# Turning each attention head's normalised output on the Vector engine instead of the Tensor engine, with the side-step schedule and handshakes reworked

A Trainium2 kernel in raw Bass, reviewed for correctness before it was run.

## The reference

~~~python
import math
import jax, jax.numpy as jnp
from jax import lax
import numpy as np
D_MODEL = 2048
BATCH = 1
SEQ = 256
DEPTH = 1
CHUNK = 64
Q_BLOCK = 128
MIX_WIDTH = D_MODEL
DIFF_HEADS = 4
DIFF_QK_DIM = 128
DIFF_V_DIM = 2 * DIFF_QK_DIM
DIFF_WIDTH = DIFF_HEADS * DIFF_V_DIM
GMLP_CHUNK = 128
GMLP_GROUPS = 8
GMLP_GROUP_DIM = 128
GMLP_WIDTH = GMLP_GROUPS * GMLP_GROUP_DIM
IN_DIM = 3 * DIFF_HEADS * 2 * DIFF_QK_DIM // 2 * 2 // 2 * 1 + 0
IN_DIM = 2 * (DIFF_HEADS * 2 * DIFF_QK_DIM) + DIFF_WIDTH + 2 * GMLP_WIDTH
NUM_BUCKETS = 32
MAX_DISTANCE = 128
FFN_HIDDEN = ((8 * D_MODEL // 3 + 255) // 256) * 256
PLE_DIM = 256
EPS = 1e-6
NEG_INF = -1e30
def rms_norm(x, g):
    x32 = x.astype(jnp.float32)
    y = x32 * lax.rsqrt(jnp.mean(x32 * x32, axis=-1, keepdims=True) + EPS)
    return (y * g.astype(jnp.float32)).astype(x.dtype)
def layer_norm(x, g, b):
    x32 = x.astype(jnp.float32)
    mu = jnp.mean(x32, axis=-1, keepdims=True)
    xc = x32 - mu
    y = xc * lax.rsqrt(jnp.mean(xc * xc, axis=-1, keepdims=True) + EPS)
    return (y * g.astype(jnp.float32) + b.astype(jnp.float32)).astype(x.dtype)
def t5_bucket(rel):
    half = NUM_BUCKETS // 2
    max_exact = half // 2
    ret = jnp.where(rel > 0, half, 0)
    n = jnp.abs(rel)
    nf = jnp.maximum(n, 1).astype(jnp.float32)
    large = max_exact + (jnp.log(nf / max_exact) / math.log(MAX_DISTANCE / max_exact)
                         * (half - max_exact)).astype(jnp.int32)
    large = jnp.minimum(large, half - 1)
    return ret + jnp.where(n < max_exact, n, large)
def diff_attention(q, k, v, lam, rel_bias):
    seq = q.shape[1]
    scale = DIFF_QK_DIM ** -0.5
    outs = []
    for blk in range(seq // Q_BLOCK):
        q0, q1 = blk * Q_BLOCK, (blk + 1) * Q_BLOCK
        qb, kb, vb = q[:, q0:q1], k[:, :q1], v[:, :q1]
        qpos = jnp.arange(q0, q1, dtype=jnp.int32)
        kpos = jnp.arange(q1, dtype=jnp.int32)
        logits = jnp.einsum('bqhmd,bkhmd->bhmqk', qb, kb).astype(jnp.float32) * scale
        bias = rel_bias[t5_bucket(kpos[None, :] - qpos[:, None])]
        bias = jnp.transpose(bias, (2, 0, 1)).astype(jnp.float32)
        mask = (kpos[None, :] // CHUNK) <= (qpos[:, None] // CHUNK)
        logits = jnp.where(mask, logits + bias[None, :, None], NEG_INF)
        probs = jax.nn.softmax(logits, axis=-1)
        attn = probs[:, :, 0] - lam * probs[:, :, 1]
        outs.append(jnp.einsum('bhqk,bkhe->bqhe', attn.astype(v.dtype), vb))
    return jnp.concatenate(outs, axis=1)
def gmlp_spatial_gate(u, vg, ln_g, ln_b, ws, bs):
    bsz, seq, _ = u.shape
    nb = seq // GMLP_CHUNK
    vn = layer_norm(vg, ln_g, ln_b).reshape(bsz, nb, GMLP_CHUNK, GMLP_GROUPS, GMLP_GROUP_DIM)
    pos = jnp.arange(GMLP_CHUNK)
    mask = (pos[None, :] // CHUNK) <= (pos[:, None] // CHUNK)
    ws_m = jnp.where(mask[None], ws, jnp.zeros_like(ws))
    s = jnp.einsum('gij,bnjgc->bnigc', ws_m, vn) + jnp.transpose(bs)[None, None, :, :, None]
    out = u.reshape(bsz, nb, GMLP_CHUNK, GMLP_GROUPS, GMLP_GROUP_DIM) * s
    return out.reshape(bsz, seq, GMLP_WIDTH)
def first_inputs(seed: int = 0) -> dict:
    key = jax.random.key(seed)
    ks = jax.random.split(key, 24)
    f32 = jnp.float32
    nrm = lambda k, shape, s: jax.random.normal(k, shape, f32) * s
    gain = lambda k, shape: 1.0 + 0.05 * jax.random.normal(k, shape, f32)
    return {
        "x": jax.random.normal(ks[0], (BATCH, SEQ, D_MODEL), f32),
        "p": jax.random.normal(ks[1], (DEPTH, BATCH, SEQ, PLE_DIM), f32),
        "w_in": nrm(ks[2], (DEPTH, D_MODEL, IN_DIM), D_MODEL ** -0.5),
        "w_out": nrm(ks[3], (DEPTH, MIX_WIDTH, D_MODEL), MIX_WIDTH ** -0.5),
        "attn_norm_g": gain(ks[4], (DEPTH, D_MODEL)),
        "ffn_norm_g": gain(ks[5], (DEPTH, D_MODEL)),
        "final_norm_g": gain(ks[6], (D_MODEL,)),
        "lambda_q1": nrm(ks[7], (DEPTH, DIFF_QK_DIM), 0.1),
        "lambda_k1": nrm(ks[8], (DEPTH, DIFF_QK_DIM), 0.1),
        "lambda_q2": nrm(ks[9], (DEPTH, DIFF_QK_DIM), 0.1),
        "lambda_k2": nrm(ks[10], (DEPTH, DIFF_QK_DIM), 0.1),
        "subln_g": gain(ks[11], (DEPTH, DIFF_V_DIM)),
        "rel_bias": nrm(ks[12], (NUM_BUCKETS, DIFF_HEADS), 0.2),
        "gmlp_ln_g": gain(ks[13], (DEPTH, GMLP_WIDTH)),
        "gmlp_ln_b": nrm(ks[14], (DEPTH, GMLP_WIDTH), 0.02),
        "gmlp_ws": nrm(ks[15], (DEPTH, GMLP_GROUPS, GMLP_CHUNK, GMLP_CHUNK), GMLP_CHUNK ** -0.5),
        "gmlp_b": gain(ks[16], (DEPTH, GMLP_GROUPS, GMLP_CHUNK)),
        "ffn_w1": nrm(ks[17], (DEPTH, D_MODEL, FFN_HIDDEN), D_MODEL ** -0.5),
        "ffn_w3": nrm(ks[18], (DEPTH, D_MODEL, FFN_HIDDEN), D_MODEL ** -0.5),
        "ffn_w2": nrm(ks[19], (DEPTH, FFN_HIDDEN, D_MODEL), FFN_HIDDEN ** -0.5),
        "pl_w_up": nrm(ks[20], (DEPTH, PLE_DIM, D_MODEL), PLE_DIM ** -0.5),
        "pl_w_gate": nrm(ks[21], (DEPTH, D_MODEL, D_MODEL), D_MODEL ** -0.5),
    }
def first_block(x, p, w_in, w_out, attn_norm_g, ffn_norm_g, final_norm_g,
              lambda_q1, lambda_k1, lambda_q2, lambda_k2, subln_g, rel_bias,
              gmlp_ln_g, gmlp_ln_b, gmlp_ws, gmlp_b, ffn_w1, ffn_w3, ffn_w2,
              pl_w_up, pl_w_gate):
    bsz, seq, _ = x.shape
    qk_cols = DIFF_HEADS * 2 * DIFF_QK_DIM
    splits = [qk_cols, 2 * qk_cols, 2 * qk_cols + DIFF_WIDTH,
              2 * qk_cols + DIFF_WIDTH + GMLP_WIDTH]
    h = x
    for i in range(DEPTH):
        a = rms_norm(h, attn_norm_g[i])
        z = a @ w_in[i]
        zq, zk, zv, zu, zg = jnp.split(z, splits, axis=-1)
        q = zq.reshape(bsz, seq, DIFF_HEADS, 2, DIFF_QK_DIM)
        k = zk.reshape(bsz, seq, DIFF_HEADS, 2, DIFF_QK_DIM)
        v = zv.reshape(bsz, seq, DIFF_HEADS, DIFF_V_DIM)
        lam_init = 0.8 - 0.6 * math.exp(-0.3 * i)
        lam = (jnp.exp(jnp.sum(lambda_q1[i].astype(jnp.float32) * lambda_k1[i].astype(jnp.float32)))
               - jnp.exp(jnp.sum(lambda_q2[i].astype(jnp.float32) * lambda_k2[i].astype(jnp.float32)))
               + lam_init)
        o_diff = diff_attention(q, k, v, lam, rel_bias)
        o_diff = rms_norm(o_diff, subln_g[i]) * (1.0 - lam_init)
        o_diff = o_diff.reshape(bsz, seq, DIFF_WIDTH)
        o_gmlp = gmlp_spatial_gate(jax.nn.gelu(zu), jax.nn.gelu(zg),
                                   gmlp_ln_g[i], gmlp_ln_b[i], gmlp_ws[i], gmlp_b[i])
        mixed = jnp.concatenate([o_diff.astype(h.dtype), o_gmlp.astype(h.dtype)], axis=-1)
        h = h + mixed @ w_out[i]
        f = rms_norm(h, ffn_norm_g[i])
        h = h + (jax.nn.silu(f @ ffn_w1[i]) * (f @ ffn_w3[i])) @ ffn_w2[i]
        h = h + (p[i] @ pl_w_up[i]) * jax.nn.sigmoid(h @ pl_w_gate[i])
    return rms_norm(h, final_norm_g)
N_META = 16
POOL_WIDTH = D_MODEL
POOL_WINDOWS = (2, 4, 8, 16)
N_POOL_GROUPS = len(POOL_WINDOWS)
POOL_GROUP = POOL_WIDTH // N_POOL_GROUPS
CONV_WIDTH = D_MODEL
CONV_K = 3
N_BRANCHES = 2
FFN_HIDDEN_2 = ((8 * D_MODEL // 3 + 255) // 256) * 256
IN_PROJ_WIDTH = POOL_WIDTH + 3 * CONV_WIDTH + N_BRANCHES * D_MODEL
def rms_norm_2(x, g):
    xf = x.astype(jnp.float32)
    y = xf * lax.rsqrt(jnp.mean(xf * xf, axis=-1, keepdims=True) + EPS)
    return (y * g.astype(jnp.float32)).astype(x.dtype)
def causal_multiscale_pool(u):
    b, l, _ = u.shape
    ug = u.reshape(b, l, N_POOL_GROUPS, POOL_GROUP).astype(jnp.float32)
    c = jnp.concatenate([jnp.zeros((b, 1, N_POOL_GROUPS, POOL_GROUP), jnp.float32),
                         jnp.cumsum(ug, axis=1)], axis=1)
    t1 = jnp.arange(1, l + 1, dtype=jnp.float32)
    outs = []
    for gi, w in enumerate(POOL_WINDOWS):
        cg = c[:, :, gi]
        c_lag = jnp.pad(cg, ((0, 0), (w - 1, 0), (0, 0)))[:, :l]
        win_sum = cg[:, 1:] - c_lag
        count = jnp.minimum(t1, jnp.float32(w))[None, :, None]
        outs.append(win_sum / count - ug[:, :, gi])
    return jnp.stack(outs, axis=2).astype(u.dtype)
def causal_depthwise_conv(v, w):
    l = v.shape[1]
    vp = jnp.pad(v, ((0, 0), (CONV_K - 1, 0), (0, 0)))
    return sum(w[k][None, None, :] * vp[:, k:k + l] for k in range(CONV_K))
def second_inputs(seed: int = 0) -> dict:
    key = jax.random.key(seed)
    ks = jax.random.split(key, 16)
    f32 = jnp.float32
    nrm = lambda k, shape, scale: jax.random.normal(k, shape, f32) * scale
    return {
        "x": nrm(ks[0], (BATCH, SEQ, D_MODEL), 1.0),
        "meta_tokens": nrm(ks[1], (N_META, D_MODEL), 1.0),
        "norm_mix_g": 1.0 + nrm(ks[2], (D_MODEL,), 0.02),
        "w_in": nrm(ks[3], (D_MODEL, IN_PROJ_WIDTH), D_MODEL ** -0.5),
        "b_gate": nrm(ks[4], (N_BRANCHES * D_MODEL,), 0.02),
        "pool_w": nrm(ks[5], (N_POOL_GROUPS, POOL_GROUP, POOL_GROUP), POOL_GROUP ** -0.5),
        "pool_scale": 1.0 + nrm(ks[6], (POOL_WIDTH,), 0.02),
        "conv_w": nrm(ks[7], (CONV_K, CONV_WIDTH), CONV_K ** -0.5),
        "conv_out_w": nrm(ks[8], (CONV_WIDTH, D_MODEL), CONV_WIDTH ** -0.5),
        "w_o": nrm(ks[9], (D_MODEL, D_MODEL), D_MODEL ** -0.5),
        "norm_ffn_g": 1.0 + nrm(ks[10], (D_MODEL,), 0.02),
        "w_gate_up": nrm(ks[11], (D_MODEL, 2 * FFN_HIDDEN_2), D_MODEL ** -0.5),
        "w_down": nrm(ks[12], (FFN_HIDDEN_2, D_MODEL), FFN_HIDDEN_2 ** -0.5),
        "norm_final_g": 1.0 + nrm(ks[13], (D_MODEL,), 0.02),
    }
def second_block(x, meta_tokens, norm_mix_g, w_in, b_gate, pool_w, pool_scale, conv_w,
              conv_out_w, w_o, norm_ffn_g, w_gate_up, w_down, norm_final_g):
    b = x.shape[0]
    meta = jnp.broadcast_to(meta_tokens[None].astype(x.dtype), (b, N_META, D_MODEL))
    h = jnp.concatenate([meta, x], axis=1)
    splits = np.cumsum([POOL_WIDTH, CONV_WIDTH, CONV_WIDTH, CONV_WIDTH, D_MODEL]).tolist()
    for _ in range(DEPTH):
        hn = rms_norm_2(h, norm_mix_g)
        proj = hn @ w_in
        u, gb_in, gc_in, v_in, ga_lin, gbr_lin = jnp.split(proj, splits, axis=-1)
        pooled = causal_multiscale_pool(u)
        y_a = jnp.einsum("blgc,gcd->blgd", pooled, pool_w).reshape(b, -1, POOL_WIDTH)
        y_a = y_a * pool_scale
        y_b = (gb_in * causal_depthwise_conv(gc_in * v_in, conv_w)) @ conv_out_w
        gates = jax.nn.sigmoid(jnp.concatenate([ga_lin, gbr_lin], axis=-1) + b_gate)
        g_a, g_b = jnp.split(gates, 2, axis=-1)
        h = h + (g_a * y_a + g_b * y_b) @ w_o
        hn = rms_norm_2(h, norm_ffn_g)
        gate, up = jnp.split(hn @ w_gate_up, 2, axis=-1)
        h = h + (jax.nn.silu(gate) * up) @ w_down
    out = rms_norm_2(h, norm_final_g)
    return out[:, N_META:]
def setup_inputs(seed=0):
    out = dict(first_inputs(seed))
    for name, value in second_inputs(seed + 1).items():
        if name != "x":
            out[name + "_2"] = value
    return out
def reference(
    x, p, w_in, w_out, attn_norm_g, ffn_norm_g, final_norm_g, lambda_q1, lambda_k1, lambda_q2,
    lambda_k2, subln_g, rel_bias, gmlp_ln_g, gmlp_ln_b, gmlp_ws, gmlp_b, ffn_w1, ffn_w3, ffn_w2,
    pl_w_up, pl_w_gate, meta_tokens_2, norm_mix_g_2, w_in_2, b_gate_2, pool_w_2, pool_scale_2,
    conv_w_2, conv_out_w_2, w_o_2, norm_ffn_g_2, w_gate_up_2, w_down_2, norm_final_g_2,
):
    x = first_block(
        x, p, w_in, w_out, attn_norm_g, ffn_norm_g, final_norm_g, lambda_q1, lambda_k1,
        lambda_q2, lambda_k2, subln_g, rel_bias, gmlp_ln_g, gmlp_ln_b, gmlp_ws, gmlp_b, ffn_w1,
        ffn_w3, ffn_w2, pl_w_up, pl_w_gate,
    )
    return second_block(
        x, meta_tokens_2, norm_mix_g_2, w_in_2, b_gate_2, pool_w_2, pool_scale_2, conv_w_2,
        conv_out_w_2, w_o_2, norm_ffn_g_2, w_gate_up_2, w_down_2, norm_final_g_2,
    )
_drawn_inputs = setup_inputs
def setup_inputs(seed=0):
    import zlib
    import numpy as np
    out = dict(_drawn_inputs(seed))
    spreads = {}
    factors = {'lambda_k1': 2.957,
     'lambda_q2': 2.884,
     'gmlp_ln_b': 7.168,
     'norm_mix_g_2': 2.977,
     'b_gate_2': 8.0,
     'pool_scale_2': 30.933,
     'norm_ffn_g_2': 14.984,
     'norm_final_g_2': 7.719}
    for name, (base, spread) in spreads.items():
        noise = np.random.default_rng([zlib.crc32(name.encode()), seed]).standard_normal(out[name].shape)
        drawn = base * np.exp(spread * noise) if base else spread * noise
        out[name] = __import__('jax').numpy.asarray(drawn.astype(out[name].dtype))
    for name, factor in factors.items():
        out[name] = (out[name] * factor).astype(out[name].dtype)
    return out
~~~

## The kernel before

This version passed the check below.

Parts that the change does not touch are left out, as marked.

~~~python
import math
from contextlib import ExitStack
import numpy as np
import concourse.bass as bass
from concourse import mybir
ALU = mybir.AluOpType
ACT = mybir.ActivationFunctionType
AXX = mybir.AxisListType.X
F32 = mybir.dt.float32
F32R = mybir.dt.float32r
P = 128
D = 2048
T = 256
META = 16
TM = META + T
KT = D // P
GC = 512
MT = GC // P
HID = 5632
HEADS = 4
CHUNK = 64
EPS = 1e-6
QSCALE = 128 ** -0.5
LAM_INIT = 0.8 - 0.6 * math.exp(-0.3 * 0)
NEG = -1e30
LINE = 512
WINDOWS = (2, 4, 8, 16)
WIDEST_FIRST = (3, 2, 1, 0)
VT0 = META - 2
BROW = 576
TOKEN_AT = 16
LOW_AT = 320
TV = TM - VT0
META_RUNS = ((VT0, META), (12, VT0), (8, 12), (0, 8))
RAWS = 4
RING = 4
AHEAD = 3
DVE_COLS = ((0, 256), (256, 768), (768, 1280))
ACT_COLS = ((1280, 1664), (1664, 2048))
# ... lines 40 to 42 left out
X_BANK = (2, 3, 4, 5, 6, 7, 2, 3)
BAND = P + T
# ... lines 45 to 105 left out
PER = {
    "res_ffn": (2, 0, 2, 1), "part": (0, 0, 0, 0), "gate": (0, 0, 1, 0), "up": (0, 1, 1, 1),
    "plgate": (5, 2, 4, 1), "ga": (0, 0, 1, 0), "gbr": (0, 0, 1, 0), "cv": (1, 0, 0, 0),
    "cg": (5, 0, 0, 0), "cb": (0, 1, 1, 1), "cout": (0, 1, 1, 1), "res_ffn2": (3, 0, 2, 1),
    "tpart": (0, 0, 0, 0),
}
MORE = {"res_ffn": 2, "res_ffn2": 2, "part": 1, "res_gate": 1, "gate": 1, "up": 1, "plgate": 3, "ga": 2, "gbr": 1,
        "cg": 1, "cb": 1, "cout": 1, "u2": 2, "cv": 0}
SIDE = {
    ("v", 0): ["keep_x0"], ("v", 1): ["turn_x2"], ("v", 2): ["keep_x1"], ("v", 3): ["turn_x3"], ("v", 4): ["squares0", "keep_x2"],
    ("v", 5): ["squares1", "keep_x3"], ("v", 6): ["squares2"], ("v", 7): ["squares3"], ("v", 8): ["token_rstd"],
    ("v", 9): ["copy_relb", "first_v"], ("v", 10): ["row_rstd"], ("v", 11): ["lines", "row_out"], ("v", 12): ["line_out", "turn_ws"],
    ("v", 13): ["ws_out"], ("v", 15): ["read_bias"], ("qk", 1): ["lambda"], ("qk", 2): ["ws_sums"], ("qk", 3): ["ws_turn0"],
    ("qk", 4): ["ws_turn1"], ("qk", 5): ["ws_turn2"], ("qk", 6): ["mask_bias"], ("qk", 7): ["ws_turn3"], ("qk", 10): ["read_sums"], ("out", 9): ["meta_squares"],
    ("g", 3): ["ws_bias"], ("u", 10): ["spatial0"], ("u", 12): ["spatial1"],
    ("u", 15): ["gate_mix1", "settle"], ("out", 3): ["turn_p"], ("out", 7): ["settle"],
    ("f1_up0", 6): ["first_ffn_rstd"], ("f1_up0", 7): ["settle"],
    ("plup", 2): ["last_residual"], ("plup", 3): ["split_meta"], ("ga", 6): ["double_rstd"], ("ga", 7): ["settle"],
    ("f2_up0", 6): ["ffn_rstd"], ("f2_up0", 7): ["settle"], ("f2_up0", 11): ["load_final_gain"],
}
EACH_TURN = {("f2_up0", 1): 0, ("f2_up0", 4): 1, ("f2_up0", 9): 2, ("f2_up0", 12): 3}
for _head in range(HEADS):
    for _step, _at in (("scores", 0), ("turn", 4), ("pv", 6), ("head_norm", 7), ("turn_out", 10)):
        _n = 1 + 6 * _head + _at
        SIDE.setdefault(("g", _n) if _n < 16 else ("u", _n - 16), []).append((_step, _head))
SIDE[("u", 0)] = ["norm_stats"]
SIDE[("u", 1)].append("norm_root")
SIDE[("u", 5)] = ["norm_scale"]
SIDE.setdefault(("u", 14), []).append("gate_mix0")
EVERY_TURN = {("f2_up1", 0): (0, 248), ("f2_up2", 0): (0, 248), ("conv", 16): (0, P), ("conv", 40): (0, P)}
FIRST_TURN = {("f1_up0", 8): (0, P), ("f1_up0", 9): (1, P), ("f1_up0", 10): (2, P), ("pool", 0): (0, P), ("pool", 1): (1, P),
              ("u", 2): (0, P), ("u", 4): (0, P), ("u", 8): (0, P), ("u", 11): (0, P),
              ("f2_up0", 8): (0, P), ("ga", 8): (0, P), ("conv", 17): (1, P), ("conv", 41): (1, P)}
def steps_of(seg, at, t):
    first = FIRST_TURN.get((seg.name, at)) if t == 0 else None
    return first or EVERY_TURN.get((seg.name, at))
class Tally:
    def __init__(self, sem):
        self.sem, self.n, self.turn, self.per = sem, 0, None, 0
    def mark(self, ins):
        ins.then_inc(self.sem, 1)
        self.n += 1
    def skip(self, k=1):
        self.n += k
    def now(self):
        return self.n if self.turn is None else self.turn * self.per + self.n
def turns_of(eng, seg, tallies, run, lead=0):
    per = [sum(PER.get(kind, (0,) * 4)[i] for kind in seg.kinds) for i in range(4)]
    whole = seg.turns if seg.turns == 1 else min(seg.turns, max(seg.peel, lead))
# ... lines 155 to 159 left out
    elif left > 1:
        start = {i: t.n for i, t in tallies.items()}
        with eng.Fori(whole, seg.turns) as turn:
            for i, t in tallies.items():
                t.turn, t.per, t.n = turn, per[i], start[i] - whole * per[i]
            run(turn, None)
        for i, t in tallies.items():
            moved = t.n - (start[i] - whole * per[i])
            assert moved == per[i], (seg.name, seg.kinds, i, moved, per[i])
            t.turn, t.n = None, start[i] + left * per[i]
def bass_two_blocks(nc, ins, out):
    SEGS, TOTAL = schedule()
    with ExitStack() as ctx:
        def sem(name):
            return ctx.enter_context(nc.semaphore(name))
        def sb(name, shape, dt=F32):
            return ctx.enter_context(nc.sbuf_tensor(name, shape, dt))
        def overlay(**shapes):
            with ExitStack() as own:
                return [own.enter_context(nc.sbuf_tensor(n, s[0], s[1])) if isinstance(s, tuple) else
                        own.enter_context(nc.sbuf_tensor(n, s, F32)) for n, s in shapes.items()]
# ... lines 181 to 185 left out
        A = sb("A", [P, KT, 2 * T], F32R)
        line, _, = overlay(line=[P, LINE], pad_line=[P, 1])
        _, qk = overlay(pad_qk=[P, 8 * BROW], qk=[P, 16, T])
        _, xtok = overlay(pad_x=[P, 8 * BROW], xtok=[P, 2, D])
        B = sb("B", [P, KT, BROW], F32R)
        h = sb("h", [P, KT, T])
        pb_copy = sb("pb_copy", [P, MT, T])
        work = sb("work", [P, MT, T])
        ident = sb("ident", [P, P])
        ones = sb("ones", [P, P])
        r_row = sb("r_row", [P, TM])
        vec2 = sb("vec2", [P, V2N])
        vec1 = sb("vec1", [P, V1K])
        small = sb("small", [P, 64])
        r_fin = sb("r_fin", [P, T])
        sumsq = sb("sumsq", [P, 2, T])
        ln_stats = sb("ln_stats", [P, 24])
        metaT = sb("metaT", [P, KT, META])
        p_in = sb("p_in", [P, 2, T])
        V, U, Gt, bias, wsT, bs_row, probs, probsT = overlay(
            V=[P, 2, 1024], U=[P, 8, T], Gt=[P, 2, 1024], bias=[P, HEADS, T], wsT=[P, 8, P], bs_row=[P, 8, P],
            probs=[P, 2, 3 * P], probsT=[P, 3 * P])
        o_head = work[:, 0:2, :]
        _, relb_in, meta_in, vin1, vin2, relb, onehot, lamv, rb = overlay(
            v_skip=[P, 2048 - 8], relb_in=[32, HEADS], meta_in=[P, 2 * P], vin1=[V1N, P], vin2=[V2N, P], relb=[32, HEADS, 32],
            onehot=[32, LINE], lamv=[P, 4, P], rb=[P, 2, P])
        _, ws_in = overlay(ws_skip=[P, 2 * 1024 + 2048 + 2048 + 1024 + 1024 + 1024], ws_in=[P, 8, P])
        silu_s, UP, _, PT = overlay(silu_s=[P, MT, T], UP=[P, KT, T], pad_pt=[P, 32], PT=([P, 2, 2 * T], F32R))
        G1, G2 = overlay(G1=[P, KT, T], G2=[P, KT, T])
        _, win_a, win_b, win_c = overlay(g1_a=[P, KT * T], win_a=[P, MT, TM], win_b=[P, MT, TM], win_c=[P, MT, TM])
        _, cvv, cvg, cvo = overlay(g1_b=[P, KT * T], cvv=[P, MT, TV], cvg=[P, MT, TV], cvo=[P, MT, T])
        _, HT, gfin_row = overlay(silu_b=[P, MT * T], HT=[P, 2, D], gfin_row=[P, D])
        sb("arena", [P, 10368])
        ps = ctx.enter_context(nc.psum_tensor("ps", [P, 8, 512], F32))
        row_sums = nc.dram_tensor("gate_row_sums", [8, P], F32, kind="Internal").ap()
        skew = nc.dram_tensor("skewed_lines", [HEADS, P, LINE + 1], F32, kind="Internal").ap()
        raw_landed = [sem(f"raw_landed{i}") for i in range(RAWS)]
        hi_ready, lo_ready, pieces_used = sem("hi_ready"), sem("lo_ready"), sem("pieces_used")
        psum_free = sem("psum_free")
        act_ready = sem("act_ready")
        v_step, s_step = sem("v_step"), sem("s_step")
        to_act, to_dve = sem("to_act"), sem("to_dve")
        v_to_pe, s_to_pe, pe_done = sem("v_to_pe"), sem("s_to_pe"), sem("pe_done")
        consts_set, gain_landed = sem("consts_set"), sem("attn_gain_landed")
# ... lines 230 to 243 left out
        NTABLES = 19
# ... lines 245 to 254 left out
        R = r_row[:, META:TM]
        B_high, B_low = B[:, :, 0:T], B[:, :, LOW_AT:LOW_AT + T]
        A_parts, B_parts = (A[:, :, 0:T], A[:, :, T:2 * T]), (B_high, B_low)
        token_parts = B[:, :, TOKEN_AT:TOKEN_AT + T], B[:, :, TOKEN_AT + T:TOKEN_AT + 2 * T]
        meta_low = tiny[:, 0, 0:MT * META].rearrange("p (k t) -> p k t", k=MT)
# ... lines 260 to 266 left out
        def _(sp):
# ... lines 268 to 275 left out
            for seg in SEGS:
                def run(turn, t):
                    done = 0
                    for name, row, col, step in seg.loads if seg.name != "plup" else seg.loads[::2]:
# ... lines 280 to 306 left out
        PLUP = next(s for s in SEGS if s.name == "plup")
        QK = next(s for s in SEGS if s.name == "qk")
# ... lines 309 to 314 left out
        def _(pool):
            pool.memset(ident[:, :], 0.0).then_inc(consts_set, 1)
            pool.memset(ones[:, :], 1.0).then_inc(consts_set, 1)
            pool.wait_ge(consts_set, 2)
# ... lines 319 to 352 left out
            small_loads(3)
        def first_tile(seg, turn, g):
            if seg.kinds == ["gate", "up"]:
                return turn * MT
# ... lines 357 to 361 left out
        def walk(eng, tallies, split, evacuate, side, each_turn, last):
            at = {"split": AHEAD}
            for seg in SEGS:
                def run(turn, t):
# ... lines 366 to 372 left out
                    for g, kind in enumerate(seg.kinds):
                        G = turn * len(seg.kinds) + seg.g0 + g
# ... lines 375 to 400 left out
        def _(act):
# ... lines 402 to 408 left out
            def split(n, slot):
# ... lines 410 to 416 left out
                act.activation(hi[:, slot % RING], raw[:, raw_slot, 2 * (slot % 2):2 * (slot % 2) + 2, :],
                               ACT.Copy).then_inc(hi_ready, 1)
            def turn_landed(n, slot):
                s = slot % (2 * RAWS)
# ... lines 421 to 521 left out
            def rsqrt_start(var, mid, r):
# ... lines 523 to 525 left out
                own.mark(act.activation(mid, var, ACT.Ln))
                wait(own)
                given.mark(act.activation(r, mid, ACT.Exp, scale=-0.5))
            def side(step, G, more):
# ... lines 530 to 536 left out
                elif step in ("squares0", "squares1", "squares2", "squares3"):
                    c = int(step[-1])
                    a, b = c // 2, c % 2
                    own.mark(act.activation(pb_copy[:, :, :], xtok[:, a, b * 1024:(b + 1) * 1024].rearrange("p (k t) -> p k t", k=4),
                                            ACT.Square, accum_out=small[:, 2 + c:3 + c]))
                    wait(own)
                elif step == "token_rstd":
                    more()
# ... lines 545 to 550 left out
                elif step == "line_out":
                    wait(pe_out)
                    pe_in.mark(act.activation(line[:, 0:BAND], ps[:, 7, 0:BAND], ACT.Copy))
                    wait(pe_in)
                    act.dma_start(skew[:, :, :].rearrange("h (r i) c -> (h r) i c", i=4)[:, :, 0:BAND],
                                  line[:, 0:BAND].unsqueeze(1).to_broadcast([P, 4, BAND])).then_inc(skew_written, 16)
# ... lines 557 to 597 left out
                elif step == "turn_p":
                    asked.skip()
                    wait(asked)
                    given.mark(act.activation(PT[:, :, 0:T], p_turned, ACT.Copy))
                elif step == "split_meta":
                    asked.skip()
                    wait(asked)
                    for a, b, hi_at, _ in meta_runs(META):
                        last = act.activation(B[:, :, hi_at:hi_at + b - a], metaT[:, :, a:b], ACT.Copy)
                    given.mark(last)
                elif step == "first_ffn_rstd":
# ... lines 609 to 620 left out
                else:
                    name, hd = step
                    if name == "scores":
                        pe_out.skip()
                        more()
                        log_exp_tables()
                        asked.skip()
                        wait(asked)
                        for blk, (a, b) in enumerate(((0, P), (P, 3 * P))):
                            for m in range(2):
                                c = 2 * blk + m
                                last = act.activation(probs[:, m, a:b], probs[:, m, a:b], ACT.Exp,
                                                      bias=small[:, 12 + c:13 + c], accum_out=small[:, 16 + c:17 + c])
                        given.mark(last)
                    elif name == "turn":
                        pe_out.skip()
                        wait(pe_out)
                        pe_in.mark(act.activation(probsT[:, :], ps[:, 2, 0:3 * P], ACT.Copy))
                    elif name == "pv":
                        pe_out.skip()
                        wait(pe_out)
                        for a in range(2):
                            last = act.activation(o_sq[:, a, :], ps[:, 7, a * T:(a + 1) * T], ACT.Square,
                                                  accum_out=small[:, 26 + a:27 + a])
                        given.mark(last)
                    elif name == "head_norm":
                        more()
                        rsqrt_start(small[:, 60:62], small[:, 62:64], small[:, 28:30])
                    elif name == "turn_out":
                        pe_out.skip()
                        wait(pe_out)
                        for i in range(2):
                            last = act.activation(B_high[:, 2 * hd + i, :], ps[:, 6, i * T:(i + 1) * T], ACT.Copy, scale=small[:, 20 + i:21 + i])
                        given.mark(last)
                        if hd % 2:
                            ready.skip()
            def first_piece():
                pe_out.skip()
                wait(pe_out)
                act.wait_ge(first_raw, 16)
                for kk in range(2):
                    if kk:
                        act.wait_ge(first_x_low, 1)
                    given.mark(high_parts(A_parts, kk, lambda i: ps[:, X_BANK[0], kk * T:(kk + 1) * T].unsqueeze(1), "attn", 1))
                    act.activation(hi[:, 0, kk, :], raw[:, 0, kk, :], ACT.Copy).then_inc(hi_ready if kk else first_hi, 1)
            def high_x(u):
                pe_out.skip()
                wait(pe_out)
                given.mark(high_parts(A_parts, 2 * u, lambda i: ps[:, X_BANK[u], i * T:(i + 1) * T].unsqueeze(1), "attn", 2))
            act.dma_start(vin1[0:KT, :], ins["attn_norm_g"][0].rearrange("(k p) -> k p", p=P)).then_inc(gain_landed, 16)
            log_exp_tables()
            act.wait_ge(consts_set, 2)
            own.mark(act.activation(small[:, 57:58], ones[:, 0:1], ACT.Copy))
            pe_out.skip()
            asked.skip()
# ... lines 676 to 684 left out
            def last():
                b0 = 4 * ((SEGS[-1].g0 + MT - 1) % 2)
                for a in range(2):
# ... lines 688 to 696 left out
                    act.wait_ge(to_dve, given.now())
                    own.mark(act.activation(small[:, 52 + a:53 + a], small[:, 43 + 4 * a:44 + 4 * a], ACT.Ln, scale=1.0 / D,
                                            bias=small[:, 38 + a:39 + a]))
                    wait(own)
                    given.mark(act.activation(r_tok[:, a:a + 1], small[:, 52 + a:53 + a], ACT.Exp, scale=-0.5))
                    asked.skip()
                    wait(asked)
                    for c, e in ACT_COLS:
                        own.mark(act.activation(HT[:, a, c:e], HT[:, a, c:e], ACT.Copy, scale=r_tok[:, a:a + 1]))
                    for i, (c, e) in enumerate(ACT_COLS):
                        act.wait_ge(s_step, own.now() - len(ACT_COLS) + i + 1)
                        act.dma_start(out[0, a * P:(a + 1) * P, c:e], HT[:, a, c:e]).then_inc(stored, 16)
            walk(act, {1: asked, 2: given, 3: ready}, split, evacuate, side, lambda quarter, turn: None, last)
        @block.vector
        def _(dve):
# ... lines 712 to 715 left out
            def step(ins):
                own.mark(ins)
                wait(own)
            def hand(ins):
                asked.mark(ins)
            def split(n, slot):
# ... lines 722 to 911 left out
            def finish_split(to, k):
                given.skip()
                wait(given)
                ready.mark(dve.tensor_tensor(some(to[1], k, 4, 0, T), work[:, :, :], some(to[0], k, 4, 0, T), ALU.subtract))
            def rsqrt(var, mid, r, src, scale, meanwhile=lambda: None):
                hand(dve.tensor_scalar(var, src, scale, EPS, ALU.mult, ALU.add))
                dve.wait_ge(to_act, asked.now())
# ... lines 919 to 922 left out
            def newton(var, mid, r):
                step(dve.tensor_tensor(mid, r, r, ALU.mult))
                step(dve.scalar_tensor_tensor(out=mid, in0=mid, scalar=-0.5, in1=var, op0=ALU.mult, op1=ALU.mult))
                return dve.scalar_tensor_tensor(out=r, in0=mid, scalar=1.5, in1=r, op0=ALU.add, op1=ALU.mult)
            def turn_h(quarter, turn):
                rows = slice(32 * quarter, 32 * quarter + 32)
                by_k = HT[:, :, :].rearrange("p a (k c) -> p k a c", c=P)
# ... lines 930 to 933 left out
            def side(what, G, more):
# ... lines 935 to 967 left out
                elif what == "row_out":
                    dve.wait_ge(pe_done, pe_out.now() - 1)
                    pe_in.mark(dve.tensor_copy(R, ps[:, 3, 0:T]))
                    wait(pe_in)
                elif what == "read_bias":
                    pass
# ... lines 974 to 978 left out
                elif what == "ws_out":
# ... lines 980 to 983 left out
                    pe_in.mark(dve.tensor_copy(metaT[:, :, :].rearrange("p (c i) t -> p c i t", i=2),
                                                 ps[:, 6, 0:KT * META].rearrange("p (i c t) -> p c i t", i=2, c=8)))
                    wait(pe_in)
                elif what == "meta_squares":
                    step(dve.tensor_tensor(tiny[:, 0, 0:KT * META], metaT[:, :, :].rearrange("p k t -> p (k t)"),
# ... lines 989 to 1054 left out
                elif what in ("gate_mix0", "gate_mix1"):
                    c = int(what[-1])
                    wait(pe_in)
                    wait(given)
                    x = V8[:, 4 * c:4 * c + 4, :]
# ... lines 1060 to 1086 left out
                elif what == "first_ffn_rstd":
# ... lines 1088 to 1090 left out
                    step(rsqrt(tiny[:, 0, :], tiny[:, 1, :], r_row[:, :], ps[:, b, 0:TM], 1.0 / D,
                               lambda: pe_in.mark(dve.memset(sumsq[:, :, :], 0.0))))
                    wait(pe_in)
                elif what == "ffn_rstd":
                    b = 4 * ((G + 1) % 2)
                    pe_out.skip()
                    wait(pe_out)
                    step(rsqrt(tiny[:, 0, 0:T], tiny[:, 1, 0:T], R, ps[:, b, 0:T], 1.0 / D,
                               lambda: pe_in.mark(dve.memset(sumsq[:, :, :], 0.0))))
                    wait(pe_in)
                elif what == "double_rstd":
                    b = 4 * ((G + 1) % 2)
                    pe_out.skip()
                    wait(pe_out)
                    step(rsqrt(tiny[:, 0, 0:T], tiny[:, 1, 0:T], r_fin[:, :], ps[:, b, 0:T], 1.0 / D,
                               lambda: pe_in.mark(dve.tensor_copy(sumsq[:, 1, :], ps[:, b, T:2 * T]))))
                    wait(pe_in)
                    step(dve.tensor_tensor(tiny[:, 0, 0:T], r_fin[:, :], r_fin[:, :], ALU.mult))
                    step(dve.tensor_tensor(tiny[:, 1, 0:T], tiny[:, 0, 0:T], sumsq[:, 1, :], ALU.mult))
# ... lines 1110 to 1112 left out
                elif what == "load_final_gain":
                    pass
                else:
                    name, hd = what
                    if name == "scores":
                        pe_out.skip()
                        wait(pe_out)
                        for m in range(2):
                            dve.scalar_tensor_tensor(out=probs[:, m, 0:P], in0=ps[:, 2 + m, 0:P], scalar=QSCALE,
                                                     in1=bias[:, hd, P:2 * P], op0=ALU.mult, op1=ALU.add)
                            last = dve.scalar_tensor_tensor(out=probs[:, m, P:3 * P], in0=ps[:, 2 + m, P:3 * P], scalar=QSCALE,
                                                            in1=bias[:, hd, :], op0=ALU.mult, op1=ALU.add)
                        step(last)
                        dve.tensor_reduce(small[:, 12:14], probs[:, :, 0:P], AXX, ALU.max, negate=True)
                        hand(dve.tensor_reduce(small[:, 14:16], probs[:, :, P:3 * P], AXX, ALU.max, negate=True))
                        more()
                        given.skip()
                        wait(given)
                        step(dve.reciprocal(small[:, 22:26], small[:, 16:20]))
                        step(dve.tensor_scalar(small[:, 52:56], small[:, 22:26], small[:, 11:12], None, ALU.mult))
                        for blk, (a, b) in enumerate(((0, P), (P, 3 * P))):
                            last = dve.tensor_scalar(probs[:, 1, a:b], probs[:, 1, a:b], small[:, 53 + 2 * blk:54 + 2 * blk], None,
                                                     ALU.mult)
                        step(last)
                        for blk, (a, b) in enumerate(((0, P), (P, 3 * P))):
                            last = dve.scalar_tensor_tensor(out=probs[:, 0, a:b], in0=probs[:, 0, a:b],
                                                            scalar=small[:, 22 + 2 * blk:23 + 2 * blk], in1=probs[:, 1, a:b],
                                                            op0=ALU.mult, op1=ALU.add)
                        pe_in.mark(last)
                    elif name == "turn":
                        pe_out.skip()
                    elif name == "pv":
                        pe_out.skip()
                        given.skip()
                    elif name == "head_norm":
                        wait(given)
                        step(rsqrt(small[:, 60:62], small[:, 62:64], small[:, 28:30], small[:, 26:28], 1.0 / 256, more))
                        for a in range(2):
                            last = dve.tensor_scalar(o_head[:, a, :], ps[:, 7, a * T:(a + 1) * T], small[:, 28 + a:29 + a], None, ALU.mult)
                        pe_in.mark(last)
                    elif name == "turn_out":
                        pe_out.skip()
                        given.skip()
                        wait(given)
                        for i in range(2):
                            last = dve.scalar_tensor_tensor(out=B_low[:, 2 * hd + i, :], in0=ps[:, 6, i * T:(i + 1) * T],
                                                            scalar=small[:, 20 + i:21 + i], in1=B_high[:, 2 * hd + i, :],
                                                            op0=ALU.mult, op1=ALU.subtract)
                        if hd % 2:
                            ready.mark(last)
                        else:
                            step(last)
            def first_piece():
                for kk in range(2):
                    given.skip()
                    wait(given)
                    low_parts(A_parts, kk, lambda i: ps[:, X_BANK[0], kk * T:(kk + 1) * T].unsqueeze(1), "attn", 1).then_inc(first_x_low, 1)
                    dve.wait_ge(hi_ready if kk else first_hi, 1)
                    dve.tensor_tensor(lo[:, 0, kk, :], raw[:, 0, kk, :], hi[:, 0, kk, :], ALU.subtract).then_inc(lo_ready if kk else first_lo, 1)
            def low_x(u):
                given.skip()
                wait(given)
                return low_parts(A_parts, 2 * u, lambda i: ps[:, X_BANK[u], i * T:(i + 1) * T].unsqueeze(1), "attn", 2)
            dve.memset(sumsq[:, :, :], 0.0)
            pe_out.skip()
            wait(pe_out)
            hand(dve.tensor_copy(vec1[:, 0:KT], ps[:, 1, 0:KT]))
            dve.wait_ge(to_act, asked.now())
            pe_out.skip(4)
# ... lines 1182 to 1187 left out
            def last():
# ... lines 1189 to 1195 left out
                for a in range(2):
                    x = HT[:, a, D - GC:D]
                    total = x
                    if a == 0:
                        dve.wait_ge(half_done, 1)
                        hand(dve.tensor_tensor(x, x, ps[:, b0, :], ALU.add))
                    else:
                        total = ps[:, b0 + 1, :]
                    given.skip()
                    wait(given)
                    r = r_tok[:, a:a + 1]
                    own.mark(dve.scalar_tensor_tensor(out=small[:, 36 + a:37 + a], in0=small[:, 43 + 4 * a:44 + 4 * a], scalar=-0.5 / D,
                                                      in1=small[:, 60 + a:61 + a], op0=ALU.mult, op1=ALU.add))
                    own.mark(dve.tensor_tensor(x, total, gfin_row[:, D - GC:D], ALU.mult))
                    given.skip()
                    wait(given)
                    wait(own)
                    step(dve.scalar_tensor_tensor(out=small[:, 62 + a:63 + a], in0=r, scalar=small[:, 36 + a:37 + a], in1=r,
                                                  op0=ALU.mult, op1=ALU.mult))
# ... lines 1215 to 1220 left out
        def _(pe):
# ... lines 1222 to 1250 left out
            def highs(seg, g, j, slot, b0, n, steps):
                buf, layout, _ = seg.reads
                X = activations(buf, layout)
# ... lines 1254 to 1264 left out
            def lows(seg, g, j, slot, b0, n):
                buf, layout, _ = seg.reads
                X = activations(buf, layout)
# ... lines 1268 to 1275 left out
            def piece(seg, g, j, slot, b0, n, steps=None):
                buf, layout, _ = seg.reads
                X = activations(buf, layout)
# ... lines 1279 to 1326 left out
            def side(seg, what, G):
# ... lines 1328 to 1345 left out
                elif what == "row_rstd":
                    wait(v_in)
                    pe.wait_ge(x_kept, 4)
                    for a in range(2):
                        last = pe.matmul(ps[:, 3, a * P:(a + 1) * P], rb[:, a, :], ident[:, :], start=True, stop=True)
                    done.mark(last)
                elif what == "turn_ws":
                    wait(v_in)
                    pe.wait_ge(tables_landed, 16 * NTABLES)
                    pe.transpose(ps[:, 6, T:T + V1N], vin1[:, :], ident[0:V1N, 0:V1N])
# ... lines 1356 to 1368 left out
                elif what in ("spatial0", "spatial1"):
                    c = int(what[-1])
                    if c:
                        wait(v_in)
                    else:
                        pe.wait_ge(gmlp_normed, 1)
                    for g in range(4):
                        for n in range(2):
                            gg = 4 * c + g
                            last = pe.matmul(ps[:, 2 + g // 2, ((g % 2) * 2 + n) * P:((g % 2) * 2 + n + 1) * P],
                                             Gt[:, n, gg * P:(gg + 1) * P], wsT[:, gg, :], start=True, stop=True)
                    done.mark(last)
                    v_in.skip()
                elif what == "turn_p":
                    v_in.skip()
                elif what == "settle":
                    wait(v_in)
                    wait(s_in)
                elif what in ("ffn_rstd", "double_rstd"):
# ... lines 1388 to 1390 left out
                    for i in range(1 if what == "ffn_rstd" else 2):
                        last = pe.matmul(ps[:, b, i * T:(i + 1) * T], ones[:, :], sumsq[:, i, :], start=True, stop=True)
                    done.mark(last)
                    v_in.skip()
                elif what == "load_final_gain":
                    pass
                elif isinstance(what, tuple):
                    name, hd = what
                    if name == "scores":
                        if hd == 0:
                            wait(v_in)
                            pe.wait_ge(psum_free, QK.g0 + 4)
                        for m in range(2):
                            q, kk = qk[:, 2 * hd + m, :], qk[:, 8 + 2 * hd + m, :]
                            pe.matmul(ps[:, 2 + m, 0:P], q[:, 0:P], kk[:, 0:P], start=True, stop=True)
                            last = pe.matmul(ps[:, 2 + m, P:3 * P], q[:, P:T], kk[:, 0:T], start=True, stop=True)
                        done.mark(last)
                        v_in.skip()
                    elif name == "turn":
                        wait(v_in)
                        for j in range(3):
                            last = pe.transpose(ps[:, 2, j * P:(j + 1) * P], probs[:, 0, j * P:(j + 1) * P], ident[:, :])
                        done.mark(last)
                    elif name == "pv":
                        s_in.skip()
                        wait(s_in)
                        heads = slice(hd * T, (hd + 1) * T)
                        pe.matmul(ps[:, 7, 0:T], probsT[:, 0:P], V[:, 0, heads], start=True, stop=True)
                        pe.matmul(ps[:, 7, T:2 * T], probsT[:, P:2 * P], V[:, 0, heads], start=True, stop=False)
                        done.mark(pe.matmul(ps[:, 7, T:2 * T], probsT[:, 2 * P:3 * P], V[:, 1, heads], start=False, stop=True))
                    elif name == "head_norm":
                        v_in.skip()
                    elif name == "turn_out":
                        wait(v_in)
                        for e in range(2):
                            for a in range(2):
                                last = pe.transpose(ps[:, 6, e * T + a * P:e * T + (a + 1) * P], o_head[:, a, e * P:(e + 1) * P], ident[:, :])
                        done.mark(last)
            def last_pieces(seg, b0):
                first = seg.pieces - RING
                for a in range(2):
                    if a == 1:
                        pe.wait_ge(residual_added, 1)
                    for j in range(first, seg.pieces):
                        n = TOTAL - seg.pieces + j
                        if a == 0:
                            pe.wait_ge(lo_ready, n + 1)
                        for kk in range(2):
                            k = 2 * j + kk
                            Xh, Xl = (x[:, k, a * P:(a + 1) * P] for x in token_parts)
                            to = ps[:, b0 + a, :]
                            pe.matmul(to, Xh, hi[:, n % RING, kk, :], start=False, stop=False, skip_group_check=True)
                            pe.matmul(to, Xh, lo[:, n % RING, kk, :], start=False, stop=False, skip_group_check=True)
                            last = pe.matmul(to, Xl, hi[:, n % RING, kk, :], start=False, stop=j == seg.pieces - 1 and kk == 1, skip_group_check=True)
                        if a == 1:
                            last.then_inc(pieces_used, 1)
                    if a == 0:
                        last.then_inc(half_done, 1)
            for seg in SEGS:
                def run(turn, t):
                    for g, kind in enumerate(seg.kinds):
                        G = turn * len(seg.kinds) + seg.g0 + g
# ... lines 1453 to 1457 left out
                        if t == 0 and g == 0 and seg.name == "qk":
                            wait(v_in)
                            wait(s_in)
                        at_end = isinstance(G, int) and G == SEGS[-1].g0 + MT - 1
                        for j in range(seg.pieces - RING if at_end else seg.pieces):
                            n = turn * seg.per_turn + seg.p0 + g * seg.pieces + j
                            slot = seg.p0 + g * seg.pieces + j + (t or 0) * seg.per_turn
                            chunk = g if seg.name == "pool" else j // 2
# ... lines 1466 to 1468 left out
                            elif seg.name == "pool" and j == 0 or seg.name not in ("pool", "plup") and g == 0 and j % 2 == 0:
                                pe.wait_ge(act_ready, seg.reads[2] + chunk + 1)
                            beside = SIDE.get((seg.name, g * seg.pieces + j), ()) if t == 0 else ()
                            if seg.reads[1] == "wide" or seg.reads[1] == "conv" and not two_passes(seg, g):
                                with_meta(seg, g, j, slot, b0, n)
# ... lines 1474 to 1489 left out
_INS = ["x", "p", "w_in", "w_out", "attn_norm_g", "ffn_norm_g", "final_norm_g", "lambda_q1", "lambda_k1", "lambda_q2",
# ... lines 1491 to 1493 left out
def kernel(**inputs):
# ... lines 1495 to 1498 left out
    for name in _INS + ["bucket_onehot"]:
        a = np.ascontiguousarray(inputs[name]) if name in inputs else bucket_onehot()
        arrays[f"in_{name}_dram"] = a
        ins[name] = nc.dram_tensor(f"in_{name}_dram", a.shape, mybir.dt.from_np(a.dtype), kind="ExternalInput").ap()
    out = nc.dram_tensor("out_dram", (1, T, D), F32, kind="ExternalOutput").ap()
# ... lines 1504 to 1507 left out
~~~

## The change

After the per-head norm, `o_head` (tokens on partitions) must become features on partitions before it is split into `B_high` and `B_low`. The change replaces four PE transposes through PSUM bank 6 with sixteen 32x32-block DVE transposes into `o_turned`, the unused half of `work`. The work is spread over two schedule positions, `turn_o0` and `turn_o1`, and a third, `out_parts`, makes the parts. PE drops out of this stage, so its marks and skips are removed and DVE hands the result straight to ACT.

~~~diff
--- before.py
+++ after.py
@@ -124,14 +124,14 @@
     ("f2_up0", 6): ["ffn_rstd"], ("f2_up0", 7): ["settle"], ("f2_up0", 11): ["load_final_gain"],
 }
 EACH_TURN = {("f2_up0", 1): 0, ("f2_up0", 4): 1, ("f2_up0", 9): 2, ("f2_up0", 12): 3}
 for _head in range(HEADS):
-    for _step, _at in (("scores", 0), ("turn", 4), ("pv", 6), ("head_norm", 7), ("turn_out", 10)):
+    for _step, _at in (("scores", 0), ("turn", 4), ("pv", 6), ("head_norm", 7), ("turn_o0", 8), ("turn_o1", 9), ("out_parts", 10)):
         _n = 1 + 6 * _head + _at
         SIDE.setdefault(("g", _n) if _n < 16 else ("u", _n - 16), []).append((_step, _head))
-SIDE[("u", 0)] = ["norm_stats"]
+SIDE[("u", 0)].append("norm_stats")
 SIDE[("u", 1)].append("norm_root")
-SIDE[("u", 5)] = ["norm_scale"]
+SIDE[("u", 5)].append("norm_scale")
 SIDE.setdefault(("u", 14), []).append("gate_mix0")
 EVERY_TURN = {("f2_up1", 0): (0, 248), ("f2_up2", 0): (0, 248), ("conv", 16): (0, P), ("conv", 40): (0, P)}
 FIRST_TURN = {("f1_up0", 8): (0, P), ("f1_up0", 9): (1, P), ("f1_up0", 10): (2, P), ("pool", 0): (0, P), ("pool", 1): (1, P),
               ("u", 2): (0, P), ("u", 4): (0, P), ("u", 8): (0, P), ("u", 11): (0, P),
@@ -204,9 +204,9 @@
         p_in = sb("p_in", [P, 2, T])
         V, U, Gt, bias, wsT, bs_row, probs, probsT = overlay(
             V=[P, 2, 1024], U=[P, 8, T], Gt=[P, 2, 1024], bias=[P, HEADS, T], wsT=[P, 8, P], bs_row=[P, 8, P],
             probs=[P, 2, 3 * P], probsT=[P, 3 * P])
-        o_head = work[:, 0:2, :]
+        o_head, o_turned = work[:, 0:2, :], work[:, 2:4, :]
         _, relb_in, meta_in, vin1, vin2, relb, onehot, lamv, rb = overlay(
             v_skip=[P, 2048 - 8], relb_in=[32, HEADS], meta_in=[P, 2 * P], vin1=[V1N, P], vin2=[V2N, P], relb=[32, HEADS, 32],
             onehot=[32, LINE], lamv=[P, 4, P], rb=[P, 2, P])
         _, ws_in = overlay(ws_skip=[P, 2 * 1024 + 2048 + 2048 + 1024 + 1024 + 1024], ws_in=[P, 8, P])
@@ -645,13 +645,15 @@
                         given.mark(last)
                     elif name == "head_norm":
                         more()
                         rsqrt_start(small[:, 60:62], small[:, 62:64], small[:, 28:30])
-                    elif name == "turn_out":
-                        pe_out.skip()
-                        wait(pe_out)
+                    elif name in ("turn_o0", "turn_o1"):
+                        pass
+                    elif name == "out_parts":
+                        asked.skip()
+                        wait(asked)
                         for i in range(2):
-                            last = act.activation(B_high[:, 2 * hd + i, :], ps[:, 6, i * T:(i + 1) * T], ACT.Copy, scale=small[:, 20 + i:21 + i])
+                            last = act.activation(B_high[:, 2 * hd + i, :], o_turned[:, i, :], ACT.Copy, scale=small[:, 20 + i:21 + i])
                         given.mark(last)
                         if hd % 2:
                             ready.skip()
             def first_piece():
@@ -1148,15 +1150,23 @@
                         wait(given)
                         step(rsqrt(small[:, 60:62], small[:, 62:64], small[:, 28:30], small[:, 26:28], 1.0 / 256, more))
                         for a in range(2):
                             last = dve.tensor_scalar(o_head[:, a, :], ps[:, 7, a * T:(a + 1) * T], small[:, 28 + a:29 + a], None, ALU.mult)
-                        pe_in.mark(last)
-                    elif name == "turn_out":
-                        pe_out.skip()
+                        own.mark(last)
+                        wait(own)
+                    elif name in ("turn_o0", "turn_o1"):
+                        by_e = o_turned.rearrange("p e (a c) -> p e a c", c=P)
+                        for q in range(4)[:2] if name == "turn_o0" else range(4)[2:]:
+                            for r in range(4):
+                                x = o_head[32 * q:32 * q + 32, :, :].rearrange("p a (e c) -> p e a c", c=P)
+                                last = dve.transpose(by_e[32 * r:32 * r + 32, :, :, 32 * q:32 * q + 32], x[:, :, :, 32 * r:32 * r + 32])
+                        if name == "turn_o1":
+                            hand(last)
+                    elif name == "out_parts":
                         given.skip()
                         wait(given)
                         for i in range(2):
-                            last = dve.scalar_tensor_tensor(out=B_low[:, 2 * hd + i, :], in0=ps[:, 6, i * T:(i + 1) * T],
+                            last = dve.scalar_tensor_tensor(out=B_low[:, 2 * hd + i, :], in0=o_turned[:, i, :],
                                                             scalar=small[:, 20 + i:21 + i], in1=B_high[:, 2 * hd + i, :],
                                                             op0=ALU.mult, op1=ALU.subtract)
                         if hd % 2:
                             ready.mark(last)
@@ -1417,16 +1427,10 @@
                         heads = slice(hd * T, (hd + 1) * T)
                         pe.matmul(ps[:, 7, 0:T], probsT[:, 0:P], V[:, 0, heads], start=True, stop=True)
                         pe.matmul(ps[:, 7, T:2 * T], probsT[:, P:2 * P], V[:, 0, heads], start=True, stop=False)
                         done.mark(pe.matmul(ps[:, 7, T:2 * T], probsT[:, 2 * P:3 * P], V[:, 1, heads], start=False, stop=True))
-                    elif name == "head_norm":
-                        v_in.skip()
-                    elif name == "turn_out":
-                        wait(v_in)
-                        for e in range(2):
-                            for a in range(2):
-                                last = pe.transpose(ps[:, 6, e * T + a * P:e * T + (a + 1) * P], o_head[:, a, e * P:(e + 1) * P], ident[:, :])
-                        done.mark(last)
+                    elif name in ("head_norm", "turn_o0", "turn_o1", "out_parts"):
+                        pass
             def last_pieces(seg, b0):
                 first = seg.pieces - RING
                 for a in range(2):
                     if a == 1:
~~~

## The check

The check is the build for the chip, then a run in the instruction-level simulator with its race detector on. The run must end, and the outputs must be finite and agree with the reference within bounds. The ways it can end:

A. it passes
B. a data race: two accesses to the same memory (SBUF, PSUM or DRAM) that nothing orders, a PSUM bank conflict among them
C. a semaphore race: a wait that different increments can meet, or an increment or clear that is not ordered with a wait and can change what the wait sees
D. deadlock or hang: instructions wait on each other for ever, whether the build finds the cycle, the simulator stops, or the run times out
E. NaN or inf turns up in an output or on the way
F. wrong values: finite, but they differ from the reference by more than the check allows
G. a read of memory that was never written or still holds another tile's data, or an access out of bounds
H. the build refuses the kernel: no space, an operand or instruction that the hardware rules do not allow, or a check of the builder such as low-precision accumulation
I. the chip stops the program with an error

## The review, before the run

**Transpose indices.** The input block is `o_head[32q+i, a, 128e+32r+j]`. The output is `by_e[32r+j, e, a, 32q+i]`, which is `o_turned[32r+j, e, 128a+32q+i]`. The old PE form put the same element at `ps[:, 6, e*T + a*P + token]`. `out_parts` reads `o_turned[:, i, :]` where the old code read `ps[:, 6, i*T:(i+1)*T]`, so the layouts agree.
- `q` covers {0,1} then {2,3}, and `r` covers 0..3. All 128 partitions and 512 columns are written before any read.
- `turn_h` already builds the same kind of four-dimensional view over 32-row quarters. Each transpose has one input, so two SBUF inputs in different quadrants cannot arise.

**Counts.** Per head:
- `v_to_pe` loses one DVE mark in `head_norm` and one PE `v_in.skip()`.
- `pe_done` loses one `done.mark`, and both DVE and ACT lose one `pe_out.skip()`.
- `to_act` gains one `hand(last)` and one ACT `asked.skip()`.
- `to_dve` and `act_ready` are unchanged.

**Order of `asked`.** The hand and the matching skip now sit one position apart, so no other hand-and-skip pair may complete between them.
- The pairs are (g,10)→(g,11), (u,0)→(u,1), (u,6)→(u,7) and (u,12)→(u,13).
- A group is eight pieces, so evacuations fall at positions 7 and 15, ahead of the side steps there; the `u` one at 7 falls inside (u,6)→(u,7), but it has no hand or skip on `asked`.
- Of the side steps, only `norm_stats` at (u,0) lies inside a pair. Its body is not shown. The root step is `norm_root` at (u,1), appended after `("out_parts", 1)` and `("turn", 2)`, so its handshake comes after the skip.
- `spatial1` precedes `turn_o1` in the (u,12) list.

**Bank 7.** This is the largest removed edge. PE formerly learned through `v_in` that `head_norm` had read bank 7, and the next `pv` overwrites that bank.
- For head 1, PE's `turn` waits only for the mark of `scores` 1, which DVE makes at (g,7), before `head_norm` 0 at (g,8). That wait no longer protects the bank.
- The replacement chain is: `head_norm` read, `wait(own)`, transposes, `hand(last)`, ACT `wait(asked)` in `out_parts` 0, ACT `turn` 1 copy with its `pe_in.mark`, then PE `wait(s_in)` in `pv` 1.
- It needs ACT to run `out_parts` hd before `turn` hd+1. Both share (g,11), (u,1) and (u,7), and the outer loop over heads appends `out_parts` first.
- After head 3, DVE's `spatial1` work follows `head_norm` 3 in program order. PE's `settle` waits on its v_to_pe mark before later segments take the bank.

**Banks 2 and 3.** The marks and waits of `scores`, `turn` and `pv` are untouched. `spatial1` still waits for DVE's mark of `spatial0`.

**SBUF hazards.**
- `o_head` is written, then `own.mark(last); wait(own)` precedes the transposes.
- ACT reads `o_turned` after `wait(asked)`. DVE reads it after `wait(given)`, which implies its own transposes finished.
- Before the next head rewrites `o_turned`, DVE has waited for ACT's `given`, and the `wait(own)` in the next `head_norm` covers its own read.

**Deadlock.** ACT at `out_parts` waits for DVE one position earlier. DVE needs only earlier work of the other engines to get there, so there is no cycle.

**Schedule dictionary.** `("u",0)` and `("u",5)` now receive tuples from the loop (n = 16 and n = 21), so `.append` finds a list and does not discard a step. ACT and PE have `pass` branches for `turn_o0` and `turn_o1`, and PE one for `out_parts`.

**Numerics.** The block transpose only moves fp32 values, and the scale and subtract operations are unchanged.

**Least trusted place.** `work[:, 2:4, :]` was outside `o_head`, and some definitions, notably `o_sq`, are hidden. If `o_sq` lay there, ACT's next `pv` could race DVE's `out_parts` read. A gelu evacuation using that half between (g,15) and (u,0) would also clobber head 1. `pb_copy`, which the earlier squares use as a dump, is the more natural home for `o_sq`. Nothing visible uses the upper half of `work` in these segments.

Chances: A 82, B 8, C 1, D 2, E 1, F 3, G 1, H 2, I 0.

Forecast: A

## The result

The version passed the check. It also gave the right result on a Trainium2 chip.

## An earlier try

An earlier version of this change deadlocked:

~~~text
DeadlockException: Deadlock detected!
simulate(): machine quiescent with 42 timeline(s) still parked — deadlock:
  core 0 I-10853: parked on DeviceAcquire { device: Engine { engine: PE, component: WAIT_STAGE }, role: OTHER, parts: DeviceParts { mask: 65535, mode: 0 } }
  core 0 I-10853: parked on SemWait { wait: SyncWait { sync_type: semaphore, id: 105, ant_name: Some("lo_ready"), wait_mode: sem_ge_imm, wait_value: Some(70), wait_reg: None }, receive_overhead_ns: 29 }
  core 0 I-10854: parked on DeviceAcquire { device: Engine { engine: PE, component: WAIT_STAGE }, role: OTHER, parts: DeviceParts { mask: 65535, mode: 0 } }
  core 0 I-10855: parked on DeviceAcquire { device: Engine { engine: PE, component: WAIT_STAGE }, role: OTHER, parts: DeviceParts { mask: 65535, mode: 0 } }
  core 0 I-10856: parked on DeviceAcquire { device: Engine { engine: PE, component: WAIT_STAGE }, role: OTHER, parts: DeviceParts { mask: 65535, mode: 0 } }
  core 0 I-10857: parked on DeviceAcquire { device: Engine { engine: PE, component: WAIT_STAGE }, role: OTHER, parts: DeviceParts { mask: 65535, mode: 0 } }
[cut]
~~~

From that version to this one:

~~~diff
--- before.py
+++ after.py
@@ -122,21 +122,21 @@
     ("f1_up0", 6): ["first_ffn_rstd"], ("f1_up0", 7): ["settle"],
     ("plup", 2): ["last_residual"], ("plup", 3): ["split_meta"], ("ga", 6): ["double_rstd"], ("ga", 7): ["settle"],
     ("f2_up0", 6): ["ffn_rstd"], ("f2_up0", 7): ["settle"], ("f2_up0", 11): ["load_final_gain"],
 }
 EACH_TURN = {("f2_up0", 1): 0, ("f2_up0", 4): 1, ("f2_up0", 9): 2, ("f2_up0", 12): 3}
 for _head in range(HEADS):
     for _step, _at in (("scores", 0), ("turn", 4), ("pv", 6), ("head_norm", 7), ("turn_o0", 8), ("turn_o1", 9), ("out_parts", 10)):
         _n = 1 + 6 * _head + _at
         SIDE.setdefault(("g", _n) if _n < 16 else ("u", _n - 16), []).append((_step, _head))
-SIDE[("u", 0)] = ["norm_stats"]
+SIDE[("u", 0)].append("norm_stats")
 SIDE[("u", 1)].append("norm_root")
-SIDE[("u", 5)] = ["norm_scale"]
+SIDE[("u", 5)].append("norm_scale")
 SIDE.setdefault(("u", 14), []).append("gate_mix0")
 EVERY_TURN = {("f2_up1", 0): (0, 248), ("f2_up2", 0): (0, 248), ("conv", 16): (0, P), ("conv", 40): (0, P)}
 FIRST_TURN = {("f1_up0", 8): (0, P), ("f1_up0", 9): (1, P), ("f1_up0", 10): (2, P), ("pool", 0): (0, P), ("pool", 1): (1, P),
               ("u", 2): (0, P), ("u", 4): (0, P), ("u", 8): (0, P), ("u", 11): (0, P),
               ("f2_up0", 8): (0, P), ("ga", 8): (0, P), ("conv", 17): (1, P), ("conv", 41): (1, P)}
 def steps_of(seg, at, t):
     first = FIRST_TURN.get((seg.name, at)) if t == 0 else None
     return first or EVERY_TURN.get((seg.name, at))
 class Tally:
~~~

## Which parts matter

Each of these was run through the same check:

- the change without its part at lines 649 to 653 (from `elif name == "turn_out":`) of the kernel before: read memory that it had not written, or went out of bounds ("RuntimeError: Attempt to read data for sbuf tensor B (id: 18) accessed memory that's potentially conflicting with /   - line (line 180, ")
- the change without its part at lines 1152 to 1154 (from `pe_in.mark(last)`) of the kernel before: deadlocked ("DeadlockException: Deadlock detected! / simulate(): machine quiescent with 43 timeline(s) still parked — deadlock: /   core 0 I-10610: parked on DeviceAcquire { device: Engine { engine: PE, component: WAIT_STAGE }, role: OTHER, parts: DeviceParts { mask: 65535, mode: 0 } }")
- the change without its part at lines 1421 to 1428 (from `elif name == "head_norm":`) of the kernel before: deadlocked ("DeadlockException: Deadlock detected! / simulate(): machine quiescent with 41 timeline(s) still parked — deadlock: /   core 0 I-10662: parked on DeviceAcquire { device: Engine { engine: PE, component: WAIT_STAGE }, role: OTHER, parts: DeviceParts { mask: 65535, mode: 0 } }")

## Why

The change moves one stage from PE to DVE, so the schedule and three counts have to move with it.

**The schedule.** `_n = 1 + 6 * _head + _at` puts `("turn_o1", 1)` at 16, which is `("u", 0)`, and `("turn_o0", 2)` at 21, which is `("u", 5)`. Neither slot held a head step before the change, because the old heads used 1, 5, 7, 8, 11 and the same plus 6, 12 and 18. A plain `SIDE[("u", 0)] = ["norm_stats"]` was therefore harmless then. Now `SIDE[("u", 0)].append("norm_stats")` and `SIDE[("u", 5)].append("norm_scale")` keep the new steps.

The earlier try decides this. It differed only by the two plain assignments, which discarded both steps, and it deadlocked.
- In code order, `("turn_o1", 1)` at (u,0) should end in DVE's `hand(last)`. That mark was gone.
- At (u,1) ACT reaches `out_parts` for head 1 and runs `asked.skip()` and `wait(asked)`. From there on its count runs one ahead of the marks that DVE makes. If the hidden `norm_stats` makes a mark on `asked` meant for a later wait, that mark meets this wait, and a later one is left short.
- At (u,1) DVE waits for `given` in `out_parts`, and its split at (u,2) waits for `hi_ready`, which ACT raises. ACT, held in its own wait, raises no more of either.
- So at the wait that is left short, ACT waits for DVE and DVE waits for ACT.

The printed message shows PE parked on `lo_ready`, 70. The visible increments of that semaphore are DVE's, so this fits a stopped DVE. With eight pieces to a group, `v`, `qk` and `g` take 16, 32 and 16 pieces, so 70 belongs to the piece at (u,5) if `piece` waits for `n + 1` as `last_pieces` does. PE had then passed `pv` 2 at (u,3), whose `wait(s_in)` stands for ACT's `turn` 2 copy, which follows `out_parts` 1. That points to a stop after `out_parts` 1, for ACT probably in `norm_root`, the last step at (u,1). The ACT and DVE parks are cut off, so the exact wait is inferred. The lost `("turn_o0", 2)` carries no mark; alone it would leave half of the columns of `o_turned` stale. That case is not run.

**ACT's side.** `out_parts` must replace `turn_out`. With that part left out, ACT keeps a branch for a name that no longer occurs and never writes the heads' part of `B_high`. The run then read `B` where the bytes still belonged to `line`, which shares its space. The likely reader is DVE's `in1=B_high[:, 2 * hd + i, :]`, though the message does not name the instruction.

**DVE's side.** With its part left out, the transposes and `hand(last)` never run. ACT waits for that mark in `out_parts`, and the run deadlocked.

**PE's side.** With its part left out, PE keeps `v_in.skip()` in `head_norm`.
- In code order PE skips for `scores` 0, `ws_bias`, `scores` 1 and `head_norm` 0, then waits at `turn` 1, (g,11).
- DVE has marked all of these but `head_norm` 0. Its next visible mark is in `scores` 2 at (g,13), which waits for PE's matmuls behind `turn` 1.
- PE waits for DVE and DVE waits for PE. The run deadlocked, as this count says it should.

**Bank 7.** PE no longer hears directly that `head_norm` has read the bank before the next `pv` overwrites it. The order now goes through ACT: `wait(own)`, the transposes, `hand(last)`, ACT's `wait(asked)` in `out_parts`, its `pe_in.mark` in the next `turn`, and PE's `wait(s_in)` in `pv`. `out_parts` of head hd and `turn` of head hd+1 share position 6·hd+11, and the loop appends the former first. Swapping them would break this chain. Whether `lo_ready`, which DVE also raises, would still order the two is not settled; not run.

**SBUF.** `own.mark(last)` and `wait(own)` order `o_head` before the transposes. The Trainium skill, page "VectorE: DVE Perf Modes", says that the DRAIN after each DVE op does not make a same-engine read after write safe. Dropping the wait is not run. DVE's `wait(given)` in `out_parts` keeps the next head from overwriting `o_turned` while ACT reads it.

**Layout.** Block (q, r) lands at `by_e[32r.., e, a, 32q..]`, so the features, the halves and the tokens sit where `ps[:, 6, ...]` had them.

**Not settled.** The lines defining `o_sq` and the bodies of `norm_stats` and of the evacuations are left out. Only the clean race-detector run and the right result on a chip speak for them.

## On a chip

The simulator pass alone would leave open whether the sixteen 32x32 transposes and their unmarked neighbours behave the same on silicon. The result stated above says that the version also gave the right result on a Trainium2 chip, so little remains open for these inputs; how often it was run there is not shown.

## The review in hindsight

The forecast was right. The step that decided it was the schedule dictionary check: "`.append` finds a list and does not discard a step", with n = 16 and n = 21 counted out. That is exactly what the earlier try got wrong.

The count section also matched the runs with parts left out. It listed the lost `v_in.skip()`, the added `hand(last)` and the ACT `asked.skip()`, and the runs without the PE part and without the DVE part deadlocked, while the run without the ACT part ended in a bad read of `B`. The bank 7 chain through ACT was traced to its lines and is the least obvious edge in the change.

One claim went further than the text: after head 3, "PE's `settle` waits on its v_to_pe mark" was stated as fact, although the mark by DVE after `head_norm` 3 is in lines not shown. The clean run supports the conclusion, not that particular edge. The review was open about the hidden `o_sq`.

## What to carry to other kernels

When a step is added to a schedule built from a table, compute every slot it lands in and look for plain assignments to those slots, because an assignment silently drops the step and its mark. When an engine leaves a handshake, remove its mark and its skip together and recount each waiter; one skip left behind deadlocked here. Then find which other buffer the removed edge was also protecting, and name the chain that now does so.
